# A change to a kernel

A Trainium2 kernel in Tile. Each change is traced through the code before it is run; then its result is given, and at the end why.

## The inputs

From the reference program:

~~~python
D_MODEL = 1024
BATCH = 1
SEQ = 1024
DEPTH = 1
MEM_LEN = 256
DIFF_HEADS = 8
DIFF_HEAD_DIM = 64
DIFF_V_DIM = 2 * DIFF_HEAD_DIM
DIFF_QK_WIDTH = DIFF_HEADS * 2 * DIFF_HEAD_DIM
DIFF_WIDTH = DIFF_HEADS * DIFF_V_DIM
CONV_WIDTH = D_MODEL
CONV_K = 3
MEM_HEADS = 4
MEM_HEAD_DIM = 256
MEM_WIDTH = MEM_HEADS * MEM_HEAD_DIM
N_BRANCH = 3
D_FF = 4 * D_MODEL
Q_BLOCK = 128
NORM_EPS = 1e-6
MASK_VALUE = -1e30
SPLIT_SIZES = (DIFF_QK_WIDTH, DIFF_QK_WIDTH, DIFF_WIDTH, 3 * CONV_WIDTH, MEM_WIDTH, N_BRANCH * D_MODEL)
SPLIT_POINTS = tuple(int(v) for v in np.cumsum(SPLIT_SIZES)[:-1])
PROJ_WIDTH = int(sum(SPLIT_SIZES))
kernel_name = "hybrid_diffattn_shortconv_memxattn_block"
_drawn_inputs = setup_inputs
def setup_inputs(seed: int = 0) -> dict:
    key = jax.random.key(seed)
    ks = jax.random.split(key, 26)
    f32 = jnp.float32
    L = DEPTH
    def nrm(k, shape, scale):
        return jax.random.normal(k, shape, f32) * scale
    def gain(k, shape):
        return 1.0 + 0.05 * jax.random.normal(k, shape, f32)
    return {
        'x': nrm(ks[0], (BATCH, SEQ, D_MODEL), 1.0),
        'mem': nrm(ks[1], (BATCH, MEM_LEN, D_MODEL), 1.0),
        'norm_mix_g': gain(ks[2], (L, D_MODEL)),
        'norm_mem_g': gain(ks[3], (L, D_MODEL)),
        'w_in': nrm(ks[4], (L, D_MODEL, PROJ_WIDTH), D_MODEL ** -0.5),
        'b_gate': nrm(ks[5], (L, N_BRANCH * D_MODEL), 0.1),
        'q_norm_g': gain(ks[6], (L, DIFF_HEAD_DIM)),
        'k_norm_g': gain(ks[7], (L, DIFF_HEAD_DIM)),
        'lam_q1': nrm(ks[8], (L, DIFF_HEAD_DIM), 0.1),
        'lam_k1': nrm(ks[9], (L, DIFF_HEAD_DIM), 0.1),
        'lam_q2': nrm(ks[10], (L, DIFF_HEAD_DIM), 0.1),
        'lam_k2': nrm(ks[11], (L, DIFF_HEAD_DIM), 0.1),
        'subln_g': gain(ks[12], (L, DIFF_V_DIM)),
        'w_attn_o': nrm(ks[13], (L, DIFF_WIDTH, D_MODEL), DIFF_WIDTH ** -0.5),
        'conv_w': nrm(ks[14], (L, CONV_K, CONV_WIDTH), CONV_K ** -0.5),
        'w_conv_o': nrm(ks[15], (L, CONV_WIDTH, D_MODEL), CONV_WIDTH ** -0.5),
        'w_mem_kv': nrm(ks[16], (L, D_MODEL, 2 * MEM_WIDTH), D_MODEL ** -0.5),
        'mq_norm_g': gain(ks[17], (L, MEM_HEAD_DIM)),
        'mk_norm_g': gain(ks[18], (L, MEM_HEAD_DIM)),
        'w_mem_o': nrm(ks[19], (L, MEM_WIDTH, D_MODEL), MEM_WIDTH ** -0.5),
        'w_o': nrm(ks[20], (L, D_MODEL, D_MODEL), D_MODEL ** -0.5),
        'norm_mlp_g': gain(ks[21], (L, D_MODEL)),
        'w_mlp_in': nrm(ks[22], (L, D_MODEL, D_FF), D_MODEL ** -0.5),
        'w_mlp_out': nrm(ks[23], (L, D_FF, D_MODEL), D_FF ** -0.5),
    }
def setup_inputs(seed=0):
    import zlib
    import numpy as np
    out = dict(_drawn_inputs(seed))
    spreads = {}
    factors = {'norm_mem_g': 8.0,
     'k_norm_g': 2.818,
     'lam_k1': 24.24,
     'lam_q2': 8.0,
     'subln_g': 12.867,
     'mq_norm_g': 8.0,
     'mk_norm_g': 8.0,
     'norm_mlp_g': 3.69}
    for name, (base, spread) in spreads.items():
        noise = np.random.default_rng([zlib.crc32(name.encode()), seed]).standard_normal(out[name].shape)
        drawn = base * np.exp(spread * noise) if base else spread * noise
        out[name] = __import__('jax').numpy.asarray(drawn.astype(out[name].dtype))
    for name, factor in factors.items():
        out[name] = (out[name] * factor).astype(out[name].dtype)
    return out
~~~

## The kernel

This version passes the check below. Parts that the changes do not touch are left out, as marked.

~~~python
import math
from contextlib import ExitStack
import concourse.bass as bass
import concourse.tile as tile
from concourse import mybir
from concourse.masks import make_identity
from concourse._compat import with_exitstack
F32 = mybir.dt.float32
F32R = mybir.dt.float32r
BF16 = mybir.dt.bfloat16
AF = mybir.ActivationFunctionType
ALU = mybir.AluOpType
AX = mybir.AxisListType
PSUM = bass.MemoryType.PSUM
DRAM = bass.MemoryType.DRAM
P = 128
D = 1024
S = 1024
NT = S // P
KT = D // P
HEADS = 8
HD = 64
MEM = 256
MH = 4
MHD = 256
DFF = 4096
EPS = 1e-6
MASK = -1e30
BIG = 3.0e38
LAM_INIT = 0.8 - 0.6 * math.exp(-0.3 * 0)
# ... lines 31 to 34 left out
SLOTS = {"s": 22, "m": 8, "fw": 4}
def f(ap):
    return ap.bitcast(F32)
@with_exitstack
def tile_hybrid_block(ctx: ExitStack, tc: tile.TileContext, x, mem, norm_mix_g, norm_mem_g, w_in, b_gate,
                      q_norm_g, k_norm_g, lam_q1, lam_k1, lam_q2, lam_k2, subln_g, w_attn_o, conv_w, w_conv_o,
                      w_mem_kv, mq_norm_g, mk_norm_g, w_mem_o, w_o, norm_mlp_g, w_mlp_in, w_mlp_out, out):
    nc = tc.nc
    V, A, G = nc.vector, nc.scalar, nc.gpsimd
    def after(ins, prev):
        kind = mybir.DependencyInfo(mybir.DependencyClass.NoSync, mybir.DependencyReason.DATA)
        tc.add_manual_dep(ins.ins, prev.ins.name, kind, reason="order")
    class InOrder:
        def __init__(self):
            self.prev = None
        def __call__(self, ins):
            if self.prev is not None:
                after(ins, self.prev)
            self.prev = ins
            return ins
    class T:
        pin = InOrder()
        @classmethod
        def matmul(cls, *a, **kw):
            return cls.pin(nc.tensor.matmul(*a, **kw))
        @classmethod
        def transpose(cls, *a, **kw):
            return cls.pin(nc.tensor.transpose(*a, **kw))
    pin_load = InOrder()
    def load(dst, src):
        return pin_load(nc.sync.dma_start(dst, src))
    def store(dst, src):
        return nc.scalar.dma_start(dst, src)
    x, mem, out = x[0], mem[0], out[0]
    w_in, b_gate, conv_w = w_in[0], b_gate[0], conv_w[0]
    w_attn_o, w_conv_o, w_mem_o, w_o = w_attn_o[0], w_conv_o[0], w_mem_o[0], w_o[0]
    w_mem_kv, w_mlp_in, w_mlp_out = w_mem_kv[0], w_mlp_in[0], w_mlp_out[0]
    const = ctx.enter_context(tc.tile_pool(name="const", bufs=1))
    dram = ctx.enter_context(tc.tile_pool(name="dram", bufs=1, space=DRAM))
    sm = ctx.enter_context(tc.tile_pool(name="sm", bufs=1))
    pool = ctx.enter_context(tc.tile_pool(name="pool", bufs=1))
    psum = ctx.enter_context(tc.tile_pool(name="psum", bufs=2, space=PSUM))
    def slot(name, dtype=F32R, shape=(P, S), tag="s"):
        return pool.tile(list(shape), dtype, tag=tag, bufs=SLOTS[tag], name=name)
    def rowt(name, dtype=F32):
        return pool.tile([P, S], dtype, tag="e", bufs=3, name=name)
    def rawt(name, shape=(P, S)):
        return pool.tile(list(shape), F32, tag="raw", bufs=3, name=name)
    def whs(name):
        return pool.tile([P, 384], F32R, tag="wh", bufs=18, name=name)
    def small(tag, shape, dtype=F32, bufs=2):
        return pool.tile(list(shape), dtype, tag=tag, bufs=bufs, name=tag)
    def ps_mm(n=512):
        return psum.tile([P, n], F32, tag="mm", name="ps_mm")
    def ps_sc(n=S):
        return psum.tile([P, n], F32, tag="sc", name="ps_sc")
    def ps_tr():
        return psum.tile([P, 4, P], F32, tag="tr", name="ps_tr")
    ident = const.tile([P, P], F32, name="ident")
    make_identity(nc, ident)
    mask = const.tile([P, S], BF16, name="mask")
    maskf = small("sq", (P, P))
    G.memset(maskf, 0.0)
    G.affine_select(out=maskf, in_=maskf, compare_op=ALU.is_ge, fill=MASK, base=0, pattern=[[-1, P]],
# ... lines 99 to 101 left out
    mhalf = const.tile([P, 4], F32, name="mhalf")
    G.memset(mhalf, -0.5)
    warm = const.tile([P, 1], F32, name="warm")
    A.activation(warm, mhalf[:, 0:1], AF.Exp)
    def col(name, src, n):
        t = const.tile([P, n], F32, name=name)
        with nc.allow_non_contiguous_dma(reason="small gains"):
            nc.scalar.dma_start(t, src.rearrange("(k p) -> p k", p=P))
        return t
    def row(name, src, n):
        t = const.tile([P, n], F32, name=name)
        nc.scalar.dma_start(t, src.unsqueeze(0).broadcast_to([P, n]))
        return t
    def rstd_of(ss, n, width, tag):
        r = sm.tile([P, width], F32, tag=tag, bufs=3, name="r")
        G.tensor_scalar(r, ss, 1.0 / n, EPS, op0=ALU.mult, op1=ALU.add)
        G.tensor_tensor(out=r, in0=r, in1=mhalf[:, 0:width], op=ALU.pow)
        return r
    turn = [0]
    def split_lo(lo, raw, hi, eng=None):
        turn[0] += 1
        eng = eng or (V if turn[0] % 2 else G)
        eng.tensor_tensor(out=lo, in0=raw, in1=f(hi), op=ALU.subtract)
    def load_w(src, n, kind, eng=None):
        kt = src.shape[0] // P
        per = min((384 if kind == "wh" else S) // n, kt)
        nr = min(S // n, kt)
        sv = src.rearrange("(k p) n -> p k n", p=P)
        his, los = [], []
        for r0 in range(0, kt, nr):
            raw = rawt("raw", (P, nr, n))
            load(raw, sv[:, r0:r0 + nr, :])
            for k0 in range(0, nr, per):
                m = min(per, nr - k0)
                mk = whs if kind == "wh" else (lambda nm: slot(nm, tag=kind))
                hi, lo = (mk(nm)[:, 0:m * n].rearrange("p (k n) -> p k n", n=n) for nm in ("whi", "wlo"))
                for a in range(0, m, max(512 // n, 1)):
                    b = min(m, a + max(512 // n, 1))
                    A.copy(out=hi[:, a:b, :], in_=raw[:, k0 + a:k0 + b, :])
                    split_lo(lo[:, a:b, :], raw[:, k0 + a:k0 + b, :], hi[:, a:b, :], eng)
                for q in range(m):
                    his.append(hi[:, q, :])
                    los.append(lo[:, q, :])
        return his, los
    def mm3_steps(ps, lhs, rhs):
        n = len(lhs[0])
        for k in range(n):
            for i, (a, b) in enumerate(((0, 0), (0, 1), (1, 0))):
                T.matmul(ps, lhsT=lhs[a][k], rhs=rhs[b][k], start=k == 0 and i == 0, stop=k == n - 1 and i == 2)
                yield
    def mm3(ps, lhs, rhs):
        for _ in mm3_steps(ps, lhs, rhs):
            pass
    class ByTok:
        def __init__(self, name):
            self.name, self.z = name, {}
        def alloc(self, hf, tag="s"):
            for c in range(2):
                for kk in range(KT // 2):
                    self.z[c, hf, kk] = slot(f"{self.name}{c}{hf}{kk}", shape=(P, 2, 512), tag=tag)
        def tok(self, t):
            return [[self.z[c, t // 4, k // 2][:, k % 2, (t % 4) * P:(t % 4 + 1) * P] for k in range(KT)]
                    for c in range(2)]
        def half(self, hf):
            return [[self.z[c, hf, k // 2][:, k % 2, :] for k in range(KT)] for c in range(2)]
        def put(self, t, xn, parts=(0, 4)):
            sl = slice((t % 4) * P, (t % 4 + 1) * P)
            for k0 in parts:
                tp = ps_tr()
                for j in range(4):
                    T.transpose(tp[:, j, :], xn[:, (k0 + j) * P:(k0 + j + 1) * P], ident)
                dst = [[self.z[c, t // 4, (k0 + j) // 2][:, :, sl] for c in range(2)] for j in (0, 2)]
                for j in range(2):
                    A.copy(out=dst[j][0], in_=tp[:, 2 * j:2 * j + 2, :])
                for j in range(2):
                    V.tensor_tensor(out=dst[j][1], in0=tp[:, 2 * j:2 * j + 2, :], in1=f(dst[j][0]), op=ALU.subtract)
    class ByChan:
        def __init__(self):
            self.z = [[], []]
        def add(self, name, tags=("s", "s")):
            for c in range(2):
                self.z[c].append(slot(f"{name}{c}", tag=tags[c]))
            return self.z[0][-1], self.z[1][-1]
        def tok(self, t):
            return [[a[:, t * P:(t + 1) * P] for a in z] for z in self.z]
        def half(self, hf):
            return [[a[:, hf * 512:(hf + 1) * 512] for a in z] for z in self.z]
    def norm_rows(xt, g_row, step=D):
        ss = sm.tile([P, 1], F32, tag="ss1", bufs=3, name="ss")
        A.activation(small("osl", (P, S), BF16), xt, AF.Square, accum_out=ss)
        r = rstd_of(ss, D, 1, "r1")
        for n in range(0, D, step):
            a = xt[:, n:n + step]
            V.scalar_tensor_tensor(out=a, in0=a, scalar=r, in1=g_row[:, n:n + step], op0=ALU.mult, op1=ALU.mult)
        return xt
    def gain_row(g):
        t = slot("g_row", F32)
        load(t, g[0].unsqueeze(0).broadcast_to([P, D]))
        return t
    m_dram = dram.tile([KT, P, S], F32, name="m_dram")
    c_dram = dram.tile([KT, P, S], F32, name="c_dram")
    o_dram = dram.tile([KT, P, S], F32, name="o_dram")
    z_dram = dram.tile([3, KT, P, S], F32, name="z_dram")
    memT = [[slot(f"memT{c}{kq}", shape=(P, 4, MEM)) for kq in range(2)] for c in "hl"]
    mts = []
    for t in range(2):
        mts.append(rowt("memt"))
        load(mts[t], mem[t * P:(t + 1) * P, :])
        if t == 0:
            gm_row = gain_row(norm_mem_g)
    units = []
    for m in range(MH):
        units += [w_mem_kv[:, m * MHD:(m + 1) * MHD], w_mem_kv[:, D + m * MHD:D + (m + 1) * MHD]]
    units += [w_in[:, QM0 + m * MHD:QM0 + (m + 1) * MHD] for m in range(MH)]
    def load_unit(i):
        return load_w(units[i], MHD, "fw" if i % 2 else "wh")
    for t in range(2):
        mn = norm_rows(mts[t], gm_row, D // 2)
        if t == 0:
            w = load_unit(0)
        for k0 in range(0, KT, 4):
            tp = ps_tr()
            for j in range(4):
                T.transpose(tp[:, j, :], mn[:, (k0 + j) * P:(k0 + j + 1) * P], ident)
            hi, lo = (memT[c][k0 // 4][:, :, t * P:(t + 1) * P] for c in range(2))
            A.copy(out=hi, in_=tp)
            V.tensor_tensor(out=lo, in0=tp, in1=f(hi), op=ALU.subtract)
    def mem_tok(t):
        return [[memT[c][k // 4][:, k % 4, t * P:(t + 1) * P] for k in range(KT)] for c in range(2)]
    def normed(ps):
        ss = sm.tile([P, 1], F32, tag="ss1", bufs=3, name="ss")
        kn = small("qk", (P, MHD), bufs=3)
        A.activation(kn, ps, AF.Square, accum_out=ss)
        r = rstd_of(ss, MHD, 1, "r1")
        V.tensor_scalar(kn, ps, r, None, op0=ALU.mult)
        return kn
    mg = const.tile([P, 3, 2], F32, name="mg")
    with nc.allow_non_contiguous_dma(reason="small gains"):
        nc.scalar.dma_start(mg[:, 0, :], mq_norm_g[0].rearrange("(k p) -> p k", p=P))
        nc.scalar.dma_start(mg[:, 1, :], mk_norm_g[0].rearrange("(k p) -> p k", p=P))
    V.tensor_tensor(out=mg[:, 2, :], in0=mg[:, 0, :], in1=mg[:, 1, :], op=ALU.mult)
    V.tensor_scalar(mg[:, 2, :], mg[:, 2, :], MHD ** -0.5, None, op0=ALU.mult)
    kT = [[None] * MH, [None] * MH]
    vm = [[None] * MH, [None] * MH]
    hT = ByTok("hT")
    hT.alloc(0)
    hT.alloc(1)
    xns = {}
    def norm_x(t):
        xt = rowt("xt")
        load(xt, x[t * P:(t + 1) * P, :])
        xns[t] = norm_rows(xt, gx_row)
    def put_x(t):
        k0 = put.get(t, 0)
        put[t] = k0 + 4
        hT.put(t, xns[t], (k0,))
    put = {}
    gx_row = gain_row(norm_mix_g)
    norm_x(0)
    for m in range(MH):
        wn = load_unit(2 * m + 1)
        if m % 2 == 0:
            for z in (kT, vm):
                for c in range(2):
                    s_ = slot("kv", shape=(P, 2, 2, MEM), tag="m")
                    z[c][m], z[c][m + 1] = s_[:, 0, :, :], s_[:, 1, :, :]
        kns = []
        for t in range(2):
            ps = ps_sc(MHD)
            mm3(ps, mem_tok(t), w)
            kns.append(normed(ps))
            if m:
                put_x(2 * m - 2 + t)
        norm_x(2 * m + 1)
        w = load_unit(2 * m + 2)
        for t in range(2):
            ps = ps_mm(MHD)
            mm3(ps, mem_tok(t), wn)
            A.copy(out=vm[0][m][:, t, :], in_=ps)
            V.tensor_tensor(out=vm[1][m][:, t, :], in0=ps, in1=f(vm[0][m])[:, t, :], op=ALU.subtract)
            if t == 0:
# ... lines 283 to 298 left out
    def q_proj(i):
        m, t = i // NT, i % NT
        if t == 2 and m + 1 < MH:
            wq[m + 1] = load_unit(2 * MH + m + 1)
        ps = ps_mm(MHD)
        yield from mm3_steps(ps, hT.tok(t), wq[m])
        qns[i] = normed(ps)
    def run(gen, n=None):
        while n is None or n > 0:
            try:
                next(gen)
            except StopIteration:
                return
            if n is not None:
                n -= 1
    qns = {}
    pts = {}
    def mem_av(j):
        m, hf = j // 2, j % 2
        pT = pts.pop(j)
        ps = ps_sc().rearrange("p (d n) -> p d n", d=2)
        for d in range(2):
            mm3(ps[:, d, :], [[vm[c][m][:, i, d * P:(d + 1) * P] for i in range(2)] for c in range(2)],
                [[pT[c][:, i, :] for i in range(2)] for c in range(2)])
        om = slot("om", F32, (P, 2, 512))
        A.copy(out=om, in_=ps)
        store(m_dram[2 * m:2 * m + 2, :, hf * 512:(hf + 1) * 512].rearrange("d p s -> p d s"), om)
    gqk = const.tile([P, 4], F32, name="gqk")
# ... lines 327 to 330 left out
    V.tensor_tensor(out=gqk[:, 2:3], in0=gqk[:, 0:1], in1=gqk[:, 1:2], op=ALU.mult)
# ... lines 332 to 337 left out
    ls = const.tile([P, 4], F32, name="ls")
    lv4 = lv.rearrange("p (a b) d -> p a b d", a=2)
    V.tensor_tensor(out=lw, in0=lv4[:, :, 0, :], in1=lv4[:, :, 1, :], op=ALU.mult)
    V.tensor_reduce(out=ls[:, 0:2], in_=lw, axis=AX.X, op=ALU.add)
    A.activation(ls[:, 2:4], ls[:, 0:2], AF.Exp)
    neglam = const.tile([P, 1], F32, name="neglam")
    V.tensor_tensor(out=neglam, in0=ls[:, 3:4], in1=ls[:, 2:3], op=ALU.subtract)
# ... lines 345 to 348 left out
    cw = const.tile([P, 3, KT], F32, name="cw")
# ... lines 350 to 378 left out
    def gate_unit(c, b):
        z = [None]
        def post(hf, ps):
            if hf == 0:
                z[0] = slot("z", F32)
            A.copy(out=z[0][:, hf * 512:(hf + 1) * 512], in_=ps)
            if hf == 1:
                store(z_dram[b, c], z[0])
        c0 = GATE0 + b * D + c * P
        return w_in[:, c0:c0 + P], post
    def fill_steps():
        us = []
# ... lines 391 to 398 left out
        for i, hf in order:
# ... lines 400 to 406 left out
    mT = ByChan()
# ... lines 408 to 411 left out
        w_src, src = srcs[b]
# ... lines 413 to 417 left out
        for k, hf in [(k, hf) for k in range(KT - 3) for hf in range(2)] + [(k, hf) for hf in range(2) for k in
                                                                           range(KT - 3, KT)]:
# ... lines 420 to 427 left out
    def load_wo(j):
        return load_w(w_o[:, wos[j][0]:wos[j][0] + wos[j][1]], wos[j][1], wos[j][2], V if j == 0 else None)
# ... lines 430 to 459 left out
    def merge_steps():
        for b in (2, 1, 0):
            yield from branch_steps(b)
# ... lines 463 to 465 left out
        for k0 in range(0, KT, 2):
# ... lines 467 to 479 left out
    def qkv(s):
# ... lines 481 to 487 left out
        ps = ps_mm(3 * P)
        mm3(ps, hT.tok(t), hd["w"])
        qk = small("qk", (P, 4, HD), bufs=3)
        A.copy(out=qk, in_=ps[:, 0:2 * P])
        vt = hd["v"][t // 4][:, t % 4, :]
        A.copy(out=vt[:, 0:P], in_=ps[:, 2 * P:3 * P])
        V.tensor_tensor(out=vt[:, P:2 * P], in0=ps[:, 2 * P:3 * P], in1=f(vt)[:, 0:P], op=ALU.subtract)
        sq = small("sq", (P, 4, HD), bufs=2)
        G.tensor_tensor(out=sq, in0=qk, in1=qk, op=ALU.mult)
        ss = sm.tile([P, 4], F32, tag="ss4", bufs=2, name="ss4")
        V.tensor_reduce(out=ss, in_=sq, axis=AX.X, op=ALU.add)
        r = rstd_of(ss, HD, 4, "r4")
        qd = small("qd", (P, 3 * P))
        G.tensor_tensor(out=qd[:, 0:2 * P].rearrange("p (c d) -> p c d", c=4), in0=qk,
                        in1=r.unsqueeze(2).broadcast_to([P, 4, HD]), op=ALU.mult)
        stt[s] = dict(qd=qd)
    def qk_transposes(s):
        h, t = s // NT, s % NT
        st, hd = stt[s], heads[h]
        tp = ps_tr()
# ... lines 508 to 511 left out
        lo, up_ = slice(0, HD), slice(HD, P)
# ... lines 513 to 519 left out
        for c, (a, b) in enumerate(sides):
            for z in (a, b):
                V.scalar_tensor_tensor(out=ql[z, c, :], in0=tp[a, 0, :], scalar=gcol[a, :], in1=f(qh)[a, c, :],
                                       op0=ALU.mult, op1=ALU.subtract)
        st.update(qh=qh, ql=ql)
    def scores(s):
        h, t = s // NT, s % NT
        st, hd = stt[s], heads[h]
        g4, n = t // 4, (t + 1) * P
        es = []
        sums = st["sums"] = sm.tile([P, 4], F32, tag="sums", bufs=4, name="sums")
        negm = sm.tile([P, 2], F32, tag="negm", bufs=2, name="negm")
        scs = [ps_sc(), ps_sc()]
        for i, q in enumerate(("qh", "ql")):
            for c in range(2):
                for g in range(g4 + 1):
                    w = 512 if g < g4 else n - g * 512
                    T.matmul(scs[c][:, g * 512:g * 512 + w], lhsT=st[q][:, c, :], rhs=hd["k"][g][:, c, 0:w],
                             start=i == 0, stop=i == 1)
        for c in range(2):
            sc = scs[c]
            V.tensor_tensor_reduce(out=sc[:, 0:n], in0=sc[:, 0:n], in1=mask[:, S - n:S], scale=-1.0, scalar=BIG,
                                   op0=ALU.add, op1=ALU.min, accum_out=negm[:, c:c + 1])
            e = rowt("e")
            A.activation(e[:, 0:n], sc[:, 0:n], AF.Exp, scale=-1.0, bias=negm[:, c:c + 1],
                         accum_out=sums[:, c:c + 1])
            es.append(e)
        V.reciprocal(sums[:, 2:4], sums[:, 0:2])
        ratio = sm.tile([P, 1], F32, tag="ratio", bufs=2, name="ratio")
        V.scalar_tensor_tensor(out=ratio, in0=sums[:, 3:4], scalar=sums[:, 0:1], in1=neglam, op0=ALU.mult,
                               op1=ALU.mult)
        for g in range(g4 + 1):
            sl = slice(g * 512, min(n, (g + 1) * 512))
            V.scalar_tensor_tensor(out=es[0][:, sl], in0=es[1][:, sl], scalar=ratio, in1=es[0][:, sl],
                                   op0=ALU.mult, op1=ALU.add)
        st["e"] = es[0]
    def a_transposes(s):
        t = s % NT
        st = stt[s]
        st["a"] = []
        for g in range(t // 4 + 1):
            nb = min(4, t + 1 - 4 * g)
            tp = ps_tr()
            for j in range(nb):
                T.transpose(tp[:, j, :], st["e"][:, g * 512 + j * P:g * 512 + (j + 1) * P], ident)
            a = slot("aT", shape=(P, 2, 4, P))
            A.copy(out=a[:, 0, 0:nb, :], in_=tp[:, 0:nb, :])
            V.tensor_tensor(out=a[:, 1, 0:nb, :], in0=tp[:, 0:nb, :], in1=f(a)[:, 0, 0:nb, :], op=ALU.subtract)
            st["a"].append(a)
    def values(s):
        h, t = s // NT, s % NT
        st, hd = stt[s], heads[h]
        av = ps_tr()
        for j in range(t + 1):
            for i in range(2):
                T.matmul(av[:, 0:2, :].rearrange("p c n -> p (c n)"), lhsT=st["a"][j // 4][:, i, j % 4, :],
                         rhs=hd["v"][j // 4][:, j % 4, :], start=j == 0 and i == 0, stop=j == t and i == 1)
        o = small("o", (P, P))
        r0 = st["sums"][:, 2:3]
        A.activation(o, av[:, 0, :], AF.Copy, scale=r0)
        V.scalar_tensor_tensor(out=o, in0=av[:, 1, :], scalar=r0, in1=o, op0=ALU.mult, op1=ALU.add)
        ss = sm.tile([P, 1], F32, tag="ss1", bufs=3, name="ss")
        A.activation(av[:, 2, :], o, AF.Square, accum_out=ss)
        r = rstd_of(ss, P, 1, "r1")
        V.tensor_scalar(o, o, r, None, op0=ALU.mult)
        st["o"] = o
    osl = [None]
    def o_out(s):
        h, t = s // NT, s % NT
        tp = ps_tr()
        T.transpose(tp[:, 0, :], stt.pop(s)["o"], ident)
        if t % 4 == 0:
            osl[0] = small("osl", (P, 512))
        A.activation(osl[0][:, (t % 4) * P:(t % 4 + 1) * P], tp[:, 0, :], AF.Copy, scale=sg)
        if t % 4 == 3:
            store(o_dram[h, :, (t // 4) * 512:(t // 4 + 1) * 512], osl[0])
    def chain(*gens):
        for g in gens:
            yield from g
    stream = chain(fill_steps(), merge_steps())
    for i in range(2):
        steps = q_proj(i)
        run(steps, 12)
        if i == 0:
            put_x(6)
        run(steps)
        put_x(7)
    ps_ = {}
    def p_transposes(i):
        tt = i % 4
        if tt == 0:
            pts[i // 4] = [slot("pT", shape=(P, 2, 512)) for _ in range(2)]
        pT = pts[i // 4]
        p_ = ps_.pop(i)
        tp = ps_tr()
        for d in range(2):
            T.transpose(tp[:, d, :], p_[:, d * P:(d + 1) * P], ident)
        sl = slice(tt * P, (tt + 1) * P)
        A.copy(out=pT[0][:, :, sl], in_=tp[:, 0:2, :])
        V.tensor_tensor(out=pT[1][:, :, sl], in0=tp[:, 0:2, :], in1=f(pT[0])[:, :, sl], op=ALU.subtract)
    for i in range(nq):
        m, t = i // NT, i % NT
        tp = ps_tr()
        qn = qns.pop(i)
        for d in range(2):
            T.transpose(tp[:, d, :], qn[:, d * P:(d + 1) * P], ident)
        qT = [small(tag, (P, 2, P), F32R) for tag in ("qh", "ql")]
        A.copy(out=qT[0], in_=tp[:, 0:2, :])
        V.tensor_tensor(out=qT[1], in0=tp[:, 0:2, :], in1=f(qT[0]), op=ALU.subtract)
        if i == nq - 2:
            nxt = iter(())
            qkv(0)
        else:
            nxt = q_proj(i + 2) if i + 2 < nq else stream
        run(nxt, 14)
        sc = ps_sc(MEM)
        mm3(sc, [[qT[c][:, d, :] for d in range(2)] for c in range(2)],
            [[kT[c][m][:, d, :] for d in range(2)] for c in range(2)])
        negm = sm.tile([P, 1], F32, tag="negm1", bufs=2, name="negm")
        V.tensor_reduce(out=negm, in_=sc, axis=AX.X, op=ALU.max, negate=True)
        sums = sm.tile([P, 2], F32, tag="sums1", bufs=3, name="sums")
        p_ = ps_[i] = small("sq", (P, MEM))
        A.activation(p_, sc, AF.Exp, bias=negm, accum_out=sums[:, 0:1])
        V.reciprocal(sums[:, 1:2], sums[:, 0:1])
        V.tensor_scalar(p_, p_, sums[:, 1:2], None, op0=ALU.mult)
        if i:
            p_transposes(i - 1)
        run(nxt, 11 if i < nq - 2 else 10)
        if i and i % 4 == 0:
            mem_av(i // 4 - 1)
    ns = HEADS * NT
    for s in range(ns):
        if s == 0:
            fill = (16, 8, 8, 1)
        elif s == ns - 1:
            fill = (10, 40, 10, 8)
        else:
            fill = (17, 7, 8, 4)
        qk_transposes(s)
        run(stream, fill[0])
        if s == 0:
            p_transposes(nq - 1)
        scores(s)
        if s == ns - 1:
            prep(2)
        if s:
            o_out(s - 1)
        if s + 1 < ns:
            qkv(s + 1)
        run(stream, fill[1])
        if s == 0:
            mem_av(2 * MH - 1)
        a_transposes(s)
        run(stream, fill[2])
        values(s)
        run(stream, fill[3])
    run(stream, 24)
    o_out(ns - 1)
    run(stream)
    acc = [slot(f"acc{t}", F32) for t in range(NT)]
    h2 = ByTok("h2")
    sums2 = const.tile([P, NT, 3], F32, name="sums2")
    g2_row = gain_row(norm_mlp_g)
    def x2_norm(t):
        ss = sm.tile([P, 1], F32, tag="ss1", bufs=3, name="ss")
        V.tensor_reduce(out=ss, in_=sums2[:, t, :], axis=AX.X, op=ALU.add)
        r = rstd_of(ss, D, 1, "r1")
        xn = xns[t] = rowt("xn")
        V.scalar_tensor_tensor(out=xn, in0=acc[t], scalar=r, in1=g2_row, op0=ALU.mult, op1=ALU.mult)
    us = {}
    w1 = {}
    NB = DFF // 256
    def load_w1(j):
        if j < 2 * NB:
            w1[j] = load_w(w_mlp_in[:, j * P:(j + 1) * P], P, "wh")
    w = ready.pop("wo")
    for j, (c0, n, _) in enumerate(wos):
        for t in range(NT):
            if t == 1 and j < 2:
                wn = load_wo(j + 1)
            xs = small("qd", (P, n))
            load(xs, x[t * P:(t + 1) * P, c0:c0 + n])
            ps = ps_mm(n)
            steps = mm3_steps(ps, mT.tok(t), w)
            if j == 2 and 2 <= t < 6:
                for k0 in (0, 4):
                    run(steps, 10)
                    h2.put(t - 2, xns[t - 2], (k0,))
            run(steps)
            a = acc[t][:, c0:c0 + n]
            V.tensor_tensor(out=a, in0=ps, in1=xs, op=ALU.add)
            A.activation(xs, a, AF.Square, accum_out=sums2[:, t, j:j + 1])
            if j == 2:
                if t == 0:
                    h2.alloc(0)
                if t == 6:
                    load_w1(0)
                x2_norm(t)
        w = wn
    def up(j, hf):
        run(up_steps(j, hf))
    def up_steps(j, hf):
        if hf == 0:
            us[j] = [slot(f"u{c}") for c in "hl"]
        sl = slice(hf * 512, (hf + 1) * 512)
        ps = ps_mm()
        yield from mm3_steps(ps, w1[j], h2.half(hf))
        r = small("osl", (P, 512))
        A.activation(r, ps, AF.Relu)
        G.tensor_tensor(out=r, in0=r, in1=r, op=ALU.mult)
        A.copy(out=us[j][0][:, sl], in_=r)
        V.tensor_tensor(out=us[j][1][:, sl], in0=r, in1=f(us[j][0])[:, sl], op=ALU.subtract)
    load_w1(1)
    h2.alloc(1, "m")
    steps = chain(up_steps(0, 0), up_steps(1, 0))
    for t in range(4, NT):
        for k0 in (0, 4):
            run(steps, 6)
            h2.put(t, xns[t], (k0,))
    run(steps)
    up(0, 1)
    load_w1(2)
    w2 = load_w(w_mlp_out[0:256, :], S, "fw")
    up(1, 1)
    for b in range(NB):
        if b:
            up(2 * b + 1, 0)
            up(2 * b + 1, 1)
        load_w1(2 * b + 3)
        if b + 1 < NB:
            up(2 * b + 2, 0)
            up(2 * b + 2, 1)
            load_w1(2 * b + 4)
        for t in range(NT):
            lhs = [[us[2 * b + i][c][:, t * P:(t + 1) * P] for i in range(2)] for c in range(2)]
            if b < NB - 1:
                ps = ps_sc()
                for sl in (slice(0, 512), slice(512, S)):
                    mm3(ps[:, sl], lhs, [[a[:, sl] for a in z] for z in w2])
                V.tensor_tensor(out=acc[t], in0=ps, in1=acc[t], op=ALU.add)
                continue
            cuts = (0, 512, S) if t < NT - 1 else (0, 512, 768, S)
            for n, sl in enumerate(slice(*c) for c in zip(cuts, cuts[1:])):
                ps = (ps_sc if n % 2 else ps_mm)(sl.stop - sl.start)
                mm3(ps, lhs, [[a[:, sl] for a in z] for z in w2])
                V.tensor_tensor(out=acc[t][:, sl], in0=ps, in1=acc[t][:, sl], op=ALU.add)
                store(out[t * P:(t + 1) * P, sl], acc[t][:, sl])
        if b + 1 < NB:
            w2 = load_w(w_mlp_out[(b + 1) * 256:(b + 2) * 256, :], S, "fw")
_INS = ["x", "mem", "norm_mix_g", "norm_mem_g", "w_in", "b_gate", "q_norm_g", "k_norm_g", "lam_q1", "lam_k1",
        "lam_q2", "lam_k2", "subln_g", "w_attn_o", "conv_w", "w_conv_o", "w_mem_kv", "mq_norm_g", "mk_norm_g",
        "w_mem_o", "w_o", "norm_mlp_g", "w_mlp_in", "w_mlp_out"]
_OUTS = [((1, 1024, 1024), "float32")]
def kernel(**inputs):
    import numpy as _np
    import concourse.bacc as _bacc
    import concourse.tile as _tile
    from concourse import mybir as _mybir
    from concourse.bass_utils import run_bass_kernel_spmd as _run
    nc = _bacc.Bacc("TRN2", target_bir_lowering=False, num_devices=1)
    arrays, args = {}, []
    for name in _INS:
        a = _np.ascontiguousarray(inputs[name])
        arrays[f"in_{name}_dram"] = a
        args.append(nc.dram_tensor(f"in_{name}_dram", a.shape, _mybir.dt.from_np(a.dtype), kind="ExternalInput").ap())
    for i, (shape, dtype) in enumerate(_OUTS):
        dt = _mybir.dt.from_np(_np.dtype(dtype))
        args.append(nc.dram_tensor(f"out_{i}_dram", shape, dt, kind="ExternalOutput").ap())
    with _tile.TileContext(nc, schedule_with_timeline_sim=True) as tc:
        tile_hybrid_block(tc, *args)
    r = _run(nc, [arrays], core_ids=[0])
    got = tuple(r.results[0][f"out_{i}_dram"] for i in range(len(_OUTS)))
    return got[0]
~~~

## The check

Each version is built for the chip and then run in the instruction-level simulator with its race detector on. The run must end, and the outputs must be finite and agree with the reference within bounds. A version can fail by a data race, a semaphore race, a deadlock, NaN or inf, wrong values, a read of memory that it has not written, or a refusal by the build. The simulator fills memory that was never written with NaN and refuses most reads of bytes that still belong to an earlier tile. Tile gives a tile its slot at its first write; tiles of one tag take their slots in the order in which the code first writes them, while other ready work may be reordered; a deadlock over slots is found when the kernel is built.

## Change 1, to the kernel above

~~~diff
--- before.py
+++ after.py
@@ -72,8 +72,9 @@
     const = ctx.enter_context(tc.tile_pool(name="const", bufs=1))
     dram = ctx.enter_context(tc.tile_pool(name="dram", bufs=1, space=DRAM))
     sm = ctx.enter_context(tc.tile_pool(name="sm", bufs=1))
-    pool = ctx.enter_context(tc.tile_pool(name="pool", bufs=1))
-    psum = ctx.enter_context(tc.tile_pool(name="psum", bufs=2, space=PSUM))
+    old = ctx.enter_context(ExitStack())
+    pool = old.enter_context(tc.tile_pool(name="pool", bufs=1))
+    psum = old.enter_context(tc.tile_pool(name="psum", bufs=2, space=PSUM))
     def slot(name, dtype=F32R, shape=(P, S), tag="s"):
         return pool.tile(list(shape), dtype, tag=tag, bufs=SLOTS[tag], name=name)
     def rowt(name, dtype=F32):
@@ -202,6 +203,9 @@
     c_dram = dram.tile([KT, P, S], F32, name="c_dram")
     o_dram = dram.tile([KT, P, S], F32, name="o_dram")
     z_dram = dram.tile([3, KT, P, S], F32, name="z_dram")
+    NG = DFF // 512
+    sw1_dram = dram.tile([NG, P, 4, 4, 256], F32, name="sw1_dram")
+    sw2_dram = dram.tile([NG, P, 4, 2, 512], F32, name="sw2_dram")
     memT = [[slot(f"memT{c}{kq}", shape=(P, 4, MEM)) for kq in range(2)] for c in "hl"]
     mts = []
     for t in range(2):
@@ -593,6 +597,37 @@
         A.activation(osl[0][:, (t % 4) * P:(t % 4 + 1) * P], tp[:, 0, :], AF.Copy, scale=sg)
         if t % 4 == 3:
             store(o_dram[h, :, (t // 4) * 512:(t // 4 + 1) * 512], osl[0])
+    def sub_(out, a, b):
+        G.tensor_tensor(out=out, in0=a, in1=b, op=ALU.subtract)
+    def sum_jobs():
+        w1b = w_mlp_in.rearrange("(h k p) (c g n) -> h k p c g n", h=2, k=4, p=P, c=2, n=256)
+        w2b = w_mlp_out.rearrange("(h g j p) (d m n) -> h g j p d m n", h=2, j=2, p=P, d=2, n=256)
+        for g in range(NG):
+            for k in range(4):
+                z = rawt("sumw", (P, 2, 2, 256))
+                for h in range(2):
+                    load(z[:, h], w1b[h, k, :, :, g, :])
+                a11, a21, a12, a22 = z[:, 0, 0], z[:, 0, 1], z[:, 1, 0], z[:, 1, 1]
+                G.tensor_tensor(out=a22, in0=a21, in1=a22, op=ALU.add)
+                sub_(a21, a11, a21)
+                sub_(a11, a22, a11)
+                sub_(a12, a12, a11)
+                G.dma_start(sw1_dram[g, :, :, k, :], z.rearrange("p a b n -> p (a b) n"))
+                yield
+        for g in range(NG):
+            for j in range(2):
+                for m in range(2):
+                    z = rawt("sumw", (P, 2, 2, 256))
+                    for h in range(2):
+                        load(z[:, h], w2b[h, g, j, :, :, m, :])
+                    b11, b12, b21, b22 = z[:, 0, 0], z[:, 0, 1], z[:, 1, 0], z[:, 1, 1]
+                    sub_(b11, b12, b11)
+                    sub_(b12, b22, b12)
+                    sub_(b22, b22, b11)
+                    sub_(b21, b21, b22)
+                    G.dma_start(sw2_dram[g, :, :, j, m * 256:(m + 1) * 256], z.rearrange("p a b n -> p (a b) n"))
+                    yield
+    jobs = sum_jobs()
     def chain(*gens):
         for g in gens:
             yield from g
@@ -670,28 +705,27 @@
         if s == 0:
             mem_av(2 * MH - 1)
         a_transposes(s)
+        run(jobs, 1)
         run(stream, fill[2])
         values(s)
         run(stream, fill[3])
     run(stream, 24)
     o_out(ns - 1)
+    run(jobs)
     run(stream)
+    x2_dram = dram.tile([NT, P, S], F32, name="x2_dram")
+    xn_dram = dram.tile([NT, P, S], F32, name="xn_dram")
     acc = [slot(f"acc{t}", F32) for t in range(NT)]
-    h2 = ByTok("h2")
     sums2 = const.tile([P, NT, 3], F32, name="sums2")
     g2_row = gain_row(norm_mlp_g)
     def x2_norm(t):
         ss = sm.tile([P, 1], F32, tag="ss1", bufs=3, name="ss")
         V.tensor_reduce(out=ss, in_=sums2[:, t, :], axis=AX.X, op=ALU.add)
         r = rstd_of(ss, D, 1, "r1")
-        xn = xns[t] = rowt("xn")
+        xn = rowt("xn")
         V.scalar_tensor_tensor(out=xn, in0=acc[t], scalar=r, in1=g2_row, op0=ALU.mult, op1=ALU.mult)
-    us = {}
-    w1 = {}
-    NB = DFF // 256
-    def load_w1(j):
-        if j < 2 * NB:
-            w1[j] = load_w(w_mlp_in[:, j * P:(j + 1) * P], P, "wh")
+        G.dma_start(xn_dram[t], xn)
+        G.dma_start(x2_dram[t], acc[t])
     w = ready.pop("wo")
     for j, (c0, n, _) in enumerate(wos):
         for t in range(NT):
@@ -700,72 +734,238 @@
             xs = small("qd", (P, n))
             load(xs, x[t * P:(t + 1) * P, c0:c0 + n])
             ps = ps_mm(n)
-            steps = mm3_steps(ps, mT.tok(t), w)
-            if j == 2 and 2 <= t < 6:
-                for k0 in (0, 4):
-                    run(steps, 10)
-                    h2.put(t - 2, xns[t - 2], (k0,))
-            run(steps)
+            mm3(ps, mT.tok(t), w)
             a = acc[t][:, c0:c0 + n]
             V.tensor_tensor(out=a, in0=ps, in1=xs, op=ALU.add)
             A.activation(xs, a, AF.Square, accum_out=sums2[:, t, j:j + 1])
             if j == 2:
-                if t == 0:
-                    h2.alloc(0)
-                if t == 6:
-                    load_w1(0)
                 x2_norm(t)
         w = wn
-    def up(j, hf):
-        run(up_steps(j, hf))
-    def up_steps(j, hf):
-        if hf == 0:
-            us[j] = [slot(f"u{c}") for c in "hl"]
-        sl = slice(hf * 512, (hf + 1) * 512)
-        ps = ps_mm()
-        yield from mm3_steps(ps, w1[j], h2.half(hf))
-        r = small("osl", (P, 512))
-        A.activation(r, ps, AF.Relu)
-        G.tensor_tensor(out=r, in0=r, in1=r, op=ALU.mult)
-        A.copy(out=us[j][0][:, sl], in_=r)
-        V.tensor_tensor(out=us[j][1][:, sl], in0=r, in1=f(us[j][0])[:, sl], op=ALU.subtract)
-    load_w1(1)
-    h2.alloc(1, "m")
-    steps = chain(up_steps(0, 0), up_steps(1, 0))
-    for t in range(4, NT):
-        for k0 in (0, 4):
-            run(steps, 6)
-            h2.put(t, xns[t], (k0,))
-    run(steps)
-    up(0, 1)
-    load_w1(2)
-    w2 = load_w(w_mlp_out[0:256, :], S, "fw")
-    up(1, 1)
-    for b in range(NB):
-        if b:
-            up(2 * b + 1, 0)
-            up(2 * b + 1, 1)
-        load_w1(2 * b + 3)
-        if b + 1 < NB:
-            up(2 * b + 2, 0)
-            up(2 * b + 2, 1)
-            load_w1(2 * b + 4)
-        for t in range(NT):
-            lhs = [[us[2 * b + i][c][:, t * P:(t + 1) * P] for i in range(2)] for c in range(2)]
-            if b < NB - 1:
-                ps = ps_sc()
-                for sl in (slice(0, 512), slice(512, S)):
-                    mm3(ps[:, sl], lhs, [[a[:, sl] for a in z] for z in w2])
-                V.tensor_tensor(out=acc[t], in0=ps, in1=acc[t], op=ALU.add)
-                continue
-            cuts = (0, 512, S) if t < NT - 1 else (0, 512, 768, S)
-            for n, sl in enumerate(slice(*c) for c in zip(cuts, cuts[1:])):
-                ps = (ps_sc if n % 2 else ps_mm)(sl.stop - sl.start)
-                mm3(ps, lhs, [[a[:, sl] for a in z] for z in w2])
-                V.tensor_tensor(out=acc[t][:, sl], in0=ps, in1=acc[t][:, sl], op=ALU.add)
-                store(out[t * P:(t + 1) * P, sl], acc[t][:, sl])
-        if b + 1 < NB:
-            w2 = load_w(w_mlp_out[(b + 1) * 256:(b + 2) * 256, :], S, "fw")
+    old.close()
+    ORDER = (1, 2, 6, 5, 7, 4, 3)
+    u_dram = dram.tile([8, NG, P, 2, 512], F32, name="u_dram")
+    def sub(eng, out, a, b):
+        eng.tensor_tensor(out=out, in0=a, in1=b, op=ALU.subtract)
+    def add(eng, out, a, b):
+        eng.tensor_tensor(out=out, in0=a, in1=b, op=ALU.add)
+    def split(hl, raw, eng):
+        A.copy(out=hl[:, 0], in_=raw)
+        sub(eng, hl[:, 1], raw, f(hl)[:, 0])
+    xp = ctx.enter_context(tc.tile_pool(name="xp", bufs=1, reuse_waits="tile"))
+    bp = ctx.enter_context(tc.tile_pool(name="bp", bufs=1, space=PSUM, reuse_waits="tile"))
+    def banks(tag):
+        return bp.tile([P, 2, 512], F32, tag=tag, bufs=2, name=tag)
+    def pair(name, n):
+        return xp.tile([P, 2, 1024 // n, n], F32R, tag="x", bufs=X_BUFS, name=name)
+    def wpair(name, n):
+        return xp.tile([P, 2, 1024 // n, n], F32R, tag="wop", bufs=4, name=name)
+    def raw4(name, n):
+        return xp.tile([P, 1024 // n, n], F32, tag="wraw", bufs=4, name=name)
+    def blk(name):
+        return xp.tile([P, 2, 512], F32, tag="h", bufs=11, name=name)
+    X_BUFS = 14
+    w1v = w_mlp_in.rearrange("(h k p) (c g n) -> h c g p k n", h=2, k=4, p=P, c=2, n=256)
+    seq1 = [(g, i) for g in range(NG) for i in ORDER]
+    seq1[0:14] = [(0, 1), (0, 2), (1, 1), (1, 2)] + [(0, i) for i in ORDER[2:]] + [(1, i) for i in ORDER[2:]]
+    R1, W1 = {}, {}
+    def load1(n):
+        if n < len(seq1):
+            g, i = seq1[n]
+            r = R1[n] = raw4("w1raw", 256)
+            if i in (1, 2, 4):
+                h, c = {1: (0, 0), 2: (1, 0), 4: (1, 1)}[i]
+                load(r, w1v[h, c, g])
+            else:
+                load(r, sw1_dram[g, :, {6: 0, 7: 1, 3: 2, 5: 3}[i]])
+    def split1(n):
+        if n < len(seq1):
+            t = W1[n] = wpair("w1", 256)
+            split(t, R1.pop(n), V)
+    X = {}
+    def alloc_x(*ks):
+        for i in ks:
+            X[i] = [pair(f"x{i}{kk}", 512) for kk in range(2)]
+    def put(i, t, src, eng):
+        cols = slice((t % 4) * P, (t % 4 + 1) * P)
+        for kk in range(2):
+            split(X[i][kk][:, :, :, cols], src[:, 2 * kk:2 * kk + 2, :], eng)
+    rows = {}
+    def load_rows(t):
+        rows[t] = blk("xr").rearrange("p h n -> p (h n)")
+        load(rows[t], xn_dram[t])
+    def tps(t):
+        tp = banks("X" if t % 2 else "Z").rearrange("p h (k n) -> p h k n", k=4)
+        for h in range(2):
+            for k in range(4):
+                T.transpose(tp[:, h, k, :], rows[t][:, h * 512 + k * P:h * 512 + (k + 1) * P], ident)
+        return tp
+    def kn(a):
+        return a.rearrange("p (k n) -> p k n", k=4)
+    r1 = {}
+    def first_half(t):
+        tp = tps(t)
+        put(1, t, tp[:, 0], V)
+        put(2, t, tp[:, 1], V)
+        r1[t] = blk("r1")
+        A.copy(out=r1[t].rearrange("p h (k n) -> p h k n", k=4), in_=tp)
+    def second_half(t):
+        tp = tps(t)
+        ra = r1.pop(t - 4)
+        tt, tu = blk("tt"), blk("tu")
+        t1, t2, t3, t4 = kn(tt[:, 0]), kn(tt[:, 1]), kn(tu[:, 0]), kn(tu[:, 1])
+        b12, b22 = tp[:, 0], tp[:, 1]
+        A.copy(out=t3, in_=b12)
+        sub(V, t1, b12, kn(ra[:, 0]))
+        sub(V, t2, b22, t1)
+        put(6, t, t2, V)
+        sub(V, t3, b22, t3)
+        put(3, t, b22, V)
+        put(5, t, t1, V)
+        put(7, t, t3, V)
+        sub(V, t4, kn(ra[:, 1]), t2)
+        put(4, t, t4, V)
+    B = {}
+    def out1(g, name, src, addend=None):
+        t = B[g, name] = blk(name)
+        if addend is None:
+            A.activation(t, src, AF.Relu)
+            V.tensor_tensor(out=t, in0=t, in1=t, op=ALU.mult)
+        else:
+            add(V, t, src, addend)
+            V.scalar_tensor_tensor(out=t, in0=t, scalar=0.0, in1=t, op0=ALU.max, op1=ALU.mult)
+    def put_u(i, g, t):
+        G.dma_start(u_dram[i, g], t)
+    ps1 = {}
+    def up(n):
+        g, i = seq1[n]
+        key = "X" if i in (1, 6, 7, 4) else "Z"
+        if i in (1, 2, 5):
+            ps1[g, key] = banks(key)
+        ps = ps1[g, key]
+        w = W1.pop(n)
+        for j in range(2):
+            for k in range(4):
+                for q, (a, b) in enumerate(((0, 0), (0, 1), (1, 0))):
+                    T.matmul(ps[:, j, :], lhsT=w[:, a, k, j * P:(j + 1) * P], rhs=X[i][k // 2][:, b, k % 2, :],
+                             start=i in (1, 2, 5) and k == 0 and q == 0, stop=k == 3 and q == 2,
+                             skip_group_check=True)
+        if i in (1, 6, 7):
+            s = B[g, "s", i] = blk("snap")
+            A.copy(out=s, in_=ps)
+        if i == 2:
+            out1(g, "c11", ps, B.pop((g, "s", 1)))
+            put_u(1, g, B[g, "c11"])
+        if i == 7:
+            out1(g, "c22", ps1[g, "Z"], B.pop((g, "s", 7)))
+            put_u(4, g, B[g, "c22"])
+        if i == 4:
+            out1(g, "c21", ps)
+            put_u(2, g, B[g, "c21"])
+        if i == 3:
+            out1(g, "c12", ps, B.pop((g, "s", 6)))
+            c11, c12, c21, c22 = (B.pop((g, c)) for c in ("c11", "c12", "c21", "c22"))
+            s1, s2 = blk("us1"), blk("us2")
+            add(V, s1, c12, c22)
+            sub(V, s2, s1, c11)
+            put_u(5, g, s1)
+            put_u(6, g, s2)
+            sub(V, c12, c11, c12)
+            put_u(7, g, c12)
+            sub(V, c21, c21, s2)
+            put_u(3, g, c21)
+    for t in range(4):
+        load_rows(t)
+    for n in range(4):
+        load1(n)
+    alloc_x(1, 2)
+    split1(0)
+    for t in range(4):
+        first_half(t)
+        load_rows(t + 4)
+    split1(1)
+    alloc_x(6, 5, 7, 4, 3)
+    for n in range(len(seq1)):
+        load1(n + 4)
+        split1(n + 2)
+        up(n)
+        if n < 4:
+            second_half(4 + n)
+    w2v = w_mlp_out.rearrange("(h g j p) (d n) -> h d g p j n", h=2, j=2, p=P, d=2)
+    seq2 = [(i, g) for i in ORDER for g in range(NG)]
+    R2, O2 = {}, {}
+    def load2(n):
+        if n < len(seq2):
+            i, g = seq2[n]
+            u, w = blk("uraw"), raw4("w2raw", 512)
+            R2[n] = u, w
+            load(u, u_dram[i, g])
+            if i in (1, 2, 3):
+                h, d = {1: (0, 0), 2: (1, 0), 3: (1, 1)}[i]
+                load(w, w2v[h, d, g])
+            else:
+                load(w, sw2_dram[g, :, {5: 0, 7: 1, 4: 2, 6: 3}[i]])
+    def split2(n):
+        if n < len(seq2):
+            u, w = R2.pop(n)
+            O2[n] = pair("u", 512), wpair("w2", 512)
+            split(O2[n][0], u, V)
+            split(O2[n][1], w, V)
+    xq = {}
+    def load_xr(th, d):
+        for jj in range(2):
+            t = xq[th, d, jj] = blk("xq")
+            load(t, x2_dram[th * 4 + 2 * jj:th * 4 + 2 * jj + 2, :, d * 512:(d + 1) * 512].rearrange("t p n -> p t n"))
+    def put_out(th, d, jj, t, js=(0, 1)):
+        for j in js:
+            r = (th * 4 + 2 * jj + j) * P
+            nc.sync.dma_start(out[r:r + P, d * 512:(d + 1) * 512], t[:, j, :])
+    ps2, sn = {}, {}
+    with tc.high_priority(offset=200):
+        for n in range(2):
+            load2(n)
+        split2(0)
+    split2(1)
+    load2(2)
+    for n, (i, g) in enumerate(seq2):
+        load2(n + 3)
+        split2(n + 2)
+        key = "X" if i in (1, 6, 7, 4) else "Z"
+        if g == 0 and i in (1, 2, 5):
+            ps2[key] = [banks(key) for _ in range(2)]
+        ps = ps2[key]
+        u, w = O2.pop(n)
+        for m in range(4):
+            for k in range(2):
+                for q, (a, b) in enumerate(((0, 0), (0, 1), (1, 0))):
+                    T.matmul(ps[m // 2][:, m % 2, :], lhsT=u[:, a, k, m * P:(m + 1) * P], rhs=w[:, b, k, :],
+                             start=i in (1, 2, 5) and g == 0 and k == 0 and q == 0,
+                             stop=g == NG - 1 and k == 1 and q == 2, skip_group_check=True)
+            if i == 3 and g == NG - 1:
+                t = sn[6][m // 2]
+                add(V, t[:, m % 2, :], ps[m // 2][:, m % 2, :], t[:, m % 2, :])
+                put_out(0, 1, m // 2, t, (m % 2,))
+        if g < NG - 1:
+            continue
+        if i in (1, 6, 7):
+            sn[i] = []
+            load_xr(*{1: (0, 0), 6: (0, 1), 7: (1, 1)}[i])
+            for jj in range(2):
+                t = blk("snap2")
+                A.copy(out=t, in_=ps[jj])
+                sn[i].append(t)
+                add(V if i == 7 else G, t, t, xq.pop((*{1: (0, 0), 6: (0, 1), 7: (1, 1)}[i], jj)))
+        if i in (2, 7):
+            k, th, d = (1, 0, 0) if i == 2 else (7, 1, 1)
+            for jj in range(2):
+                t = sn[k][jj]
+                add(V, t, ps2["Z"][jj], t)
+                put_out(th, d, jj, t)
+        if i == 4:
+            load_xr(1, 0)
+            for jj in range(2):
+                t = xq.pop((1, 0, jj))
+                add(V, t, ps[jj], t)
+                put_out(1, 0, jj, t)
 _INS = ["x", "mem", "norm_mix_g", "norm_mem_g", "w_in", "b_gate", "q_norm_g", "k_norm_g", "lam_q1", "lam_k1",
         "lam_q2", "lam_k2", "subln_g", "w_attn_o", "conv_w", "w_conv_o", "w_mem_kv", "mq_norm_g", "mk_norm_g",
         "w_mem_o", "w_o", "norm_mlp_g", "w_mlp_in", "w_mlp_out"]
~~~

### Trace

1. Hunks in order.
 - Pools: `pool` and `psum` move into the closable stack `old`.
 - DRAM: `sw1_dram` and `sw2_dram` are added.
 - `sum_jobs`: GpSimd forms weight combinations in tag `raw`, loads on sync, stores on the GpSimd queue. One job runs per `s`.
 - Output projection: `h2.put` interleaving goes, and `x2_norm` stores `xn` and `acc[t]` to DRAM.
 - MLP: `old.close()`, then `xp` (tags x 14, wop 4, wraw 4, h 11) and `bp` (tags X and Z, two slots each, `[P, 2, 512]` F32).
 - Layer 1: `first_half`, `second_half`, `up` over the reordered `seq1`.
 - Layer 2: `load2`, `split2`, seven products, outputs from `snap2` and `xq` blocks.

2. Does `sum_jobs` cover the weights, under legal shapes? `w1b` splits 1024 rows as 2·4·128 and 4096 columns as 2·8·256, so `w1b[h, k, :, :, g, :]` is [128, 2, 256], which fits `z[:, h]`. There are 8·4 + 8·2·2 = 64 jobs, `ns` is 64, and `run(jobs)` drains any remainder. A job tile is 4 KiB, the size of the largest other `raw` tiles. GpSimd touches SBUF only. Covered.

3. Do the combinations match their indices? The four positions of `z` end as S2, S3, S4, S1, where S1 = a21+a22, S2 = S1−a11, S3 = a11−a21 and S4 = a12−S2. `{6: 0, 7: 1, 3: 2, 5: 3}` reads them in that order. For w2 the positions are T1, T3, b21−T2, T2, and `{5: 0, 7: 1, 4: 2, 6: 3}` agrees. On the x side, `second_half` gives t1 = b12−b11, t2 = b22−t1, t3 = b22−b12 and t4 = b21−t2. The negated fourth factor makes X end as P1+P6+P7−P4. The algebra holds.

4. Does SBUF hold the new pools? x is 14·8 = 112 KiB, wop 4·8 = 32, wraw 4·4 = 16, h 11·4 = 44; the sum is 208896 bytes. The Trainium skill's SBUF page leaves about 208 KiB, or about 212,800 bytes, so about 3,900 bytes remain for `const` and `sm`. The closed pool's printed tags: s, m, fw 34·4096 = 139264; e 12288; raw 12288; wh 18·1536 = 27648; sq 2048; osl 4096; qk 3072; qh 2048; ql 2048; qd 3072; o 1024. That also sums to 208896 bytes, and the earlier version fitted it beside the same `const` and `sm` (`sums2` was there already). The new total therefore fits. In PSUM, each X or Z slot is 4 KiB, two banks; 2·2 + 2·2 = 8 banks, exactly the bank count on the PSUM page.

5. Do the accumulation groups lose partial sums? `ps[:, j, :]` is a whole 2 KiB bank, and `start=i in (1, 2, 5) and k == 0 and q == 0` is raised once per bank at the head of its chain. The X chain 1, 6, 7, 4 keeps its bits between products, and `A.copy(out=s, in_=ps)` snapshots it midway. The PSUM page allows a synchronised read in mid-group, so values are sound.

6. Tag h at the start: after four `first_half` calls, `rows[4..7]` and `r1[0..3]` hold 8 slots. At n=0 `up(0)` writes one `snap` and `second_half(4)` writes `tt` and `tu`, making 11 of 11. Then `rows[4]`, `r1[0]`, `tt` and `tu` go, leaving 7. This tag alone does not jam.

7. PSUM tags now, since chains live long. `seq1` starts (0,1), (0,2), (1,1), (1,2), (0,6), (0,5), (0,7), (0,4), (0,3). The transposes take `banks("X" if t % 2 else "Z")`. The first halves t=0..3 use Z, X, Z, X, and `put` with the `r1` copy frees them. In the loop:
 - n=0: `up(0)` is (0,1) and allocates `ps1[0, "X"]`. `second_half(4)` takes a Z.
 - n=1: `up(1)` is (0,2) and takes a Z, read by `out1` for c11 and then free. `second_half(5)` takes the other X slot and frees it after its puts.
 - n=2: `up(2)` is (1,1); `i in (1, 2, 5)` allocates `ps1[1, "X"]` in the slot that t=5 left. `second_half(6)` takes a Z.
 - n=3: `up(3)` is (1,2), on Z. `second_half(7)` has odd t, so it asks for a third X.

8. Can either X slot be free by then? `ps1[0, "X"]` is written again by (0,6), (0,7), (0,4) through `ps = ps1[g, key]`, and its last read is `out1(g, "c21", ps)` at (0,4), n=7. `ps1[1, "X"]` lives to (1,4), later still. With `bufs=2`, both slots are held.

9. Could (0,6) and (0,4) run ahead of the t=7 transposes? `up(4)` reads `rhs=X[i][k // 2][:, b, k % 2, :]`, all 512 columns of X[6]. Columns 384..511 are written only by `put(6, t, t2, V)` with t=7, from the `tp` that cannot get its slot. Product 4 likewise needs `put(4, t, t4, V)` from t=7. Besides, `T.matmul` and `T.transpose` both pass through `T.pin`, so the PE order puts the t=7 transposes before `up(4)`.

10. Might t=7 take its slot before `ps1[1, "X"]`? Tiles of one tag are first written in code order, and the pin fixes `up(2)` ahead of `tps(7)`. `up(2)` can run: X[1] was complete after the first halves, weights for n=2 are split before it, and its slot becomes free after t=5. So the ring closes: the t=7 transpose waits for an X slot, the slot waits for (0,4), and (0,4) waits for X[4] and for the chain products behind the t=7 transpose. No schedule escapes.

11. Remaining places. In layer 2, X and Z each take two slots per chain. Chain Z of product 2 is read by `add(V, t, ps2["Z"][jj], t)` before product 5 reallocates; X is allocated once, at product 1. No similar ring there. `u_dram` indices 1, 2, 4, 5, 6, 7, 3 are all written by `put_u` before `load2` reads them. `high_priority(offset=200)` and `reuse_waits="tile"` concern builder behaviour not printed, and nothing is rested on them. Left-out lines (`branch_steps`, `prep`, `qkv` and others) were not judged; they precede the MLP.

12. Weighing: the sums, indices and space close. The one certain fault is tag X of `bp`, where two open chains hold both slots while the t=7 transposes need a third before either chain can advance. It holds on every schedule and is expected when the build allocates slots, before any value is computed. The forecast is a deadlock.

Verdict before the run: it deadlocks (chance of passing: 4 in 100).

### Result

The version deadlocked.

~~~text
DeadlockException: Deadlock detected!
Tile X_17276 (needed by I-17277, InstMatmult from kernel.py::62) is waiting for a slot of tag 'X' (without tag= or offset=, a tile's tag is its name) of pool 'bp' (bufs=2); all of that tag's slots are held by X_17041, X_17179.
Tile w1_17375 (needed by I-17376, InstTensorCopy from kernel.py::752) is waiting for a slot of tag 'wop' of pool 'xp' (bufs=4); all of that tag's slots are held by w1_17176, w1_17244, w1_17314, w1_17345.
Tile w1raw_17441 (needed by I-17442, InstDMACopy from kernel.py::65) is waiting for a slot of tag 'wraw' of pool 'xp' (bufs=4); all of that tag's slots are held by w1raw_17312, w1raw_17343, w1raw_17373, w1raw_17408.
If the tiles on a line above must be live at the same time, raise bufs= for their tag or give some of them another tag.
  line 988, in kernel: with _tile.TileContext(nc, schedule_with_timeline_sim=True) as tc:
~~~

## Trying a fix

Steps 7 to 10 found this. X_17276 is the tile `tps(7)` asks for; X_17041 and X_17179 are `ps1[0, "X"]` and `ps1[1, "X"]`. The `wop` and `wraw` lines follow: the four held `w1` tiles await products from `up(4)` on, behind the blocked transposes.

~~~diff
--- before.py
+++ after.py
@@ -795,5 +795,5 @@
         load(rows[t], xn_dram[t])
     def tps(t):
-        tp = banks("X" if t % 2 else "Z").rearrange("p h (k n) -> p h k n", k=4)
+        tp = banks("X" if t % 2 and t < 7 else "Z").rearrange("p h (k n) -> p h k n", k=4)
         for h in range(2):
             for k in range(4):
~~~

The t=7 transposes now take a Z slot. Before (0,5) every Z tile is short-lived: t=4, (0,2), t=6, (1,2) and t=7 free in turn, and t=5 leaves X before (1,1) needs it. Tag `h` peaks at 11 of 11 at n=0, then falls; pool sizes stay unchanged. The remaining risk is a fault the deadlock hid: a numeric bound on the seven-product sums, or a race over the reused pools or DRAM tiles. Chance of passing: 83 in 100.

The patched version passed the check.

The pass confirms that tag X jammed only through the t=7 request, and that the values, layer 2 and the reused pools hold under the check; the patched version was not run on a chip. The patch cures the fault and keeps the change whole. The t=6 and t=7 transposes and `up(3)` now share the two Z slots. Sending every `second_half` transpose to Z is another place to mend.

## Why change 1 failed

The rule comes from the message and the code: the build stops when every slot of a tag is held and no holder can be released before the request is met. Before the change, the MLP took its transposes from tag `tr` through `ps_tr` and its accumulation groups from `mm` and `sc`, so no transpose there waited for the slot of an open chain.

On a chip. The build stops while the instructions are being ordered, so no program exists and nothing reaches a chip.

The trace in hindsight. Step 7 decided it, by listing the X allocations up to t=7; steps 8 to 10 closed the ring through product 4 and `T.pin`. Recounted and agreeing: 208896 bytes for both the new and the old printed tags, eight PSUM banks, 64 jobs, 11 then 7 slots of tag h, n=7 for (0, 4). The failing run settled tag X alone. The patched version's pass bears out steps 2 to 6 and 11 as far as the check reaches, but isolates neither `reuse_waits="tile"` nor `high_priority`. Step 12 leaned on no left-out line.

To carry over. When temporary tiles share a tag with long-lived ones, such as accumulators that stay open across several products, list the tag's first writes in code order and check that each gets a slot without needing work that depends on the request or is pinned behind it.
